# A change to a kernel

A Trainium2 kernel in Tile. Each change is traced through the code before it is run; then its result is given, and at the end why.

## The inputs

From the reference program:

~~~python
D_MODEL = 1024
BATCH = 1
SEQ = 512
DEPTH = 1
GRID_W = 64
CTX_LEN = 256
D_INNER = 2 * D_MODEL
HEAD_DIM = 64
N_HEADS = D_INNER // HEAD_DIM
N_GROUPS = 8
HPG = N_HEADS // N_GROUPS
D_STATE = 128
SSM_CONV = 4
SSM_PAD = (2, 1)
CHUNK = 128
D_CONF = D_MODEL
CONF_KERNEL = 31
CONF_PAD = (CONF_KERNEL // 2, CONF_KERNEL // 2)
EPS = 1e-6
GN = N_GROUPS * D_STATE
X_END = D_INNER
B_END = X_END + GN
C_END = B_END + GN
DT_END = C_END + 2 * N_HEADS
Z_END = DT_END + D_INNER
GLU_END = Z_END + 2 * D_CONF
CG_END = GLU_END + D_CONF
IN_COLS = CG_END + 2 * D_MODEL
kernel_name = 'hybrid_ssd_conformer_prefix_block'
_first_inputs = setup_inputs
_narrow_inputs = setup_inputs
~~~

The reference program's inputs, by name, type and shape:

~~~text
x: float32 [1, 512, 1024]
c: float32 [1, 1024]
ctx: float32 [1, 256, 1024]
c_ctx: float32 [1024]
w_mod: float32 [1, 1024, 3072]
b_mod: float32 [1, 3072]
norm_w: float32 [1, 1024]
w_in: float32 [1, 1024, 11328]
ssm_conv_w: float32 [1, 4, 4096]
ssm_conv_b: float32 [1, 4096]
dt_bias: float32 [1, 2, 32]
a_log: float32 [1, 2, 32]
d_skip: float32 [1, 32]
ssm_norm_w: float32 [1, 2048]
w_out_ssm: float32 [1, 2048, 1024]
conf_conv_w: float32 [1, 31, 1024]
conf_conv_b: float32 [1, 1024]
conf_ln_w: float32 [1, 1024]
conf_ln_b: float32 [1, 1024]
w_out_conf: float32 [1, 1024, 1024]
w_out: float32 [1, 1024, 1024]
final_norm_w: float32 [1024]
~~~

## The kernel

This version passes the check below. Parts that the changes do not touch are left out, as marked.

~~~python
from contextlib import ExitStack
import concourse.bass as bass
import concourse.tile as tile
from concourse import mybir
from concourse.masks import make_identity
from concourse._compat import with_exitstack
F32 = mybir.dt.float32
F32R = mybir.dt.float32r
AF = mybir.ActivationFunctionType
ALU = mybir.AluOpType
PSUM = bass.MemoryType.PSUM
DRAM = bass.MemoryType.DRAM
P = 128
D = 1024
KO = D // P
L = 512
LC = 256
LT = L + LC
NG = 8
R = 4
NCH = L // P
NCC = LC // P
EPS = 1e-6
GRID = 64
ROWS = L // GRID
TAPS = 31
UPAD = GRID + TAPS - 1
CW = L + LC + 6
CO = CW - 3
CX = L + 3
PACK = [
# ... lines 32 to 34 left out
OFF = {}
# ... lines 36 to 39 left out
NPACK = _o
OPEN = (("dt", 0), ("xs", 0), ("xs", 1))
LAB = 4
EARLY = {0: 0, 2: 1, 4: 2, 6: 3}
def block_order():
    order = [("dt", 0)]
    n2 = 0
    for g in range(NG):
        order += [("xs", 2 * g), ("xs", 2 * g + 1), ("B", g), ("C", g), ("z", 2 * g), ("z", 2 * g + 1)]
        if g in EARLY:
            order += [("gb", EARLY[g]), ("ga", EARLY[g])]
        else:
            order += [("g2", n2)]
            n2 += 1
    ne = len(EARLY)
    order += [("g2", n2), ("g2", n2 + 1)]
    n2 += 2
    for i in range(KO - ne):
        order += [("gb", ne + i), ("ga", ne + i), ("cg", 2 * i), ("cg", 2 * i + 1), ("g1", 2 * i), ("g1", 2 * i + 1)]
        if n2 + i < KO:
            order += [("g2", n2 + i)]
    for d in range(KO):
        order += [("ws0", d), ("mg", d), ("ws1", d)]
    for d in range(KO):
        order += [("wc", d), ("wo", d)]
    return order
ORDER = block_order()
@with_exitstack
def hybrid_block(ctx: ExitStack, tc: tile.TileContext, x, cx, pack, wmod, bgate, wall, fnw, out):
    nc = tc.nc
    V, S, T, G = nc.vector, nc.scalar, nc.tensor, nc.gpsimd
    const = ctx.enter_context(tc.tile_pool(name="const", bufs=1))
    dram = ctx.enter_context(tc.tile_pool(name="dram", bufs=1, space=DRAM))
    wpool = ctx.enter_context(tc.tile_pool(name="wpool", bufs=2))
    hx_stack = ExitStack()
    hpool = hx_stack.enter_context(tc.tile_pool(name="hpool", bufs=1, side="right"))
    pk = const.tile([P, NPACK], F32, name="pk")
    nc.sync.dma_start(out=pk, in_=pack)
    cwh = pk[:, OFF["confw"][0]:OFF["confw"][0] + OFF["confw"][1]].rearrange("p (k t) -> p k t", t=TAPS)
    V.tensor_scalar(cwh, cwh, 0.5, None, op0=ALU.mult)
    def pv(name):
        o, w = OFF[name]
        return pk[:, o:o + w]
    ident = const.tile([P, P], F32, name="ident")
    make_identity(nc, ident)
    tu = const.tile([P, P], F32, name="tu")
    tl = const.tile([P, P], F32, name="tl")
    ones = const.tile([P, P], F32, name="ones")
    G.memset(ones, 1.0)
    G.affine_select(out=tu, in_=ones, compare_op=ALU.is_ge, fill=0.0, base=0, pattern=[[1, P]], channel_multiplier=-1)
    G.affine_select(out=tl, in_=ones, compare_op=ALU.is_ge, fill=0.0, base=0, pattern=[[-1, P]], channel_multiplier=1)
    epsc = const.tile([P, 1], F32, name="epsc")
    G.memset(epsc, EPS)
    dtT = const.tile([P, 2, NCH + NCC, NG * R], F32, name="dtT")
    laN = const.tile([P, 2, NCH, NG * R], F32, name="laN")
    wend = const.tile([P, 2, NCH + NCC, NG * R], F32, name="wend")
    dec = const.tile([P, NCH - 1, 2, NG * R], F32, name="dec")
    ssq = const.tile([P, NG, NCH], F32, name="ssq")
    la_d = dram.tile([NCH, NG, 2 * R, P], F32, name="la_d")
    rs_d = dram.tile([NG, NCH, P], F32, name="rs_d")
    y_d = dram.tile([2 * NG, P, L], F32, name="y_d")
    cg_d = dram.tile([KO, P, L], F32, name="cg_d")
    cv_d = dram.tile([KO, P, L], F32, name="cv_d")
    m1d = dram.tile([KO, P, L], F32, name="m1_d")
    t2d = dram.tile([KO, P, L], F32, name="t2_d")
    scs = const.tile([P, KO, 2, 2], F32R, name="scs")
    wctr = [0]
    def follow(ins, prev):
        tc.add_manual_dep(ins.ins, prev.ins.name,
                          mybir.DependencyInfo(mybir.DependencyClass.NoSync, mybir.DependencyReason.DATA),
                          reason="activation table order")
    loaded = []
    def prefetch(pool=wpool, tag="raw", bufs=2, queue=nc.sync):
        i = wctr[0]
        wctr[0] += 1
        raw = pool.tile([P, KO * P], F32, name="raw", tag=tag, bufs=bufs)
        queue.dma_start(out=raw, in_=wall[i])
        loaded.append((ORDER[i], raw))
    def wraw(kind, idx, *where):
        if not loaded:
            prefetch(*where)
        what, raw = loaded.pop(0)
        assert what == (kind, idx), (what, kind, idx)
        return raw
    def wblock(kind, idx):
        raw = wraw(kind, idx).rearrange("p (k c) -> p k c", k=KO)
        hi = wpool.tile([P, KO, P], F32R, name="whi", tag="whi", bufs=3)
        lo = wpool.tile([P, KO, P], F32R, name="wlo", tag="wlo", bufs=3)
        with tc.high_priority():
            S.copy(hi, raw)
            V.tensor_sub(lo, raw, hi.bitcast(F32))
        return hi, lo
    def evac(dst, src):
        with tc.high_priority():
            S.copy(dst, src)
    def split(dst_hi, dst_lo, src):
        S.copy(dst_hi, src)
        V.tensor_sub(dst_lo, src, dst_hi.bitcast(F32))
    def log_exp_table(after):
        t = S.preload_act_table_set("natural_log_exp_and_others")
        follow(t, after)
        return t
    def rsqrt_small(pool, tag, v, scale, after=None):
        n = v.shape[1]
        m = pool.tile([P, n], F32, name=tag + "m", tag=tag + "m")
        V.tensor_scalar(m, v, scale, EPS, op0=ALU.mult, op1=ALU.add)
        r = pool.tile([P, n], F32, name=tag + "r", tag=tag + "r")
        i = S.activation(r, m, AF.Ln)
        if after is not None:
            follow(i, after)
        S.activation(r, r, AF.Exp, scale=-0.5)
        t = pool.tile([P, n], F32, name=tag + "t", tag=tag + "t")
        V.tensor_mul(t, r, r)
        V.tensor_mul(t, t, m)
        V.tensor_scalar(t, t, -0.5, 1.5, op0=ALU.mult, op1=ALU.add)
        V.tensor_mul(r, r, t)
        return r
    hx = [hpool.tile([P, KO, L], F32R, name=f"hx{i}") for i in range(2)]
    hc_stack = ExitStack()
    hcpool = hc_stack.enter_context(tc.tile_pool(name="hcpool", bufs=1, side="right"))
    hc = [hcpool.tile([P, KO, LC], F32R, name=f"hc{i}") for i in range(2)]
    pp = ctx.enter_context(tc.tile_pool(name="pp", bufs=1, space=PSUM, reuse_waits="tile"))
    pxt, pxn = ["px"], [0]
    def acc_tile():
        pxn[0] += 1
        tag = pxt[pxn[0] % len(pxt)]
        return pp.tile([P, L], F32, name="px", tag=tag, bufs=2 if tag == "px" else 1)
    taps, opened = [], {}
    def fill(n):
        while n > 0 and taps:
            try:
                next(taps[0])
                n -= 1
            except StopIteration:
                taps.pop(0)
    def conv_in(pool, pp, d):
        pb, _ = proj(pp, "gb", d)
        th = pool.tile([P, L], F32, name="th", tag="gt", bufs=GT[0])
# ... lines 178 to 181 left out
        up = pool.tile([P, ROWS, UPAD], F32, name="up", tag="up", bufs=2)
# ... lines 183 to 188 left out
    def conv_taps(pool, d, up, done):
        ac = [pool.tile([P, ROWS, GRID], F32, name=f"ac{i}", tag=f"ac{i}", bufs=AC[0]) for i in range(2)]
        S.activation(ac[0], up[:, :, 0:GRID], AF.Identity, scale=cwh[:, d, 0:1], bias=pv("confb")[:, d:d + 1])
        S.mul(ac[1], up[:, :, 1:1 + GRID], cwh[:, d, 1:2])
        for t in range(2, TAPS):
            a = ac[t % 2]
            V.scalar_tensor_tensor(out=a, in0=up[:, :, t:t + GRID], scalar=cwh[:, d, t:t + 1], in1=a, op0=ALU.mult, op1=ALU.add)
            if t % 2:
                yield
        V.tensor_add(ac[0], ac[0], ac[1])
        done(d, ac[0].rearrange("p r w -> p (r w)"))
    GT, AC = [1], [1]
    def proj(pool, kind, idx, with_ctx=False):
        if (kind, idx) in opened:
            return opened.pop((kind, idx))
        hi, lo = wblock(kind, idx)
        px = acc_tile()
        pc = None
        if with_ctx:
            pc = pool.tile([P, L], F32, name="pc", tag="pc", bufs=1)[:, 0:LC]
        for k in range(KO):
            first, last = k == 0, k == KO - 1
            T.matmul(px, hi[:, k, :], hx[0][:, k, :], start=first, stop=False)
            T.matmul(px, hi[:, k, :], hx[1][:, k, :], start=False, stop=False)
            if with_ctx:
                T.matmul(pc, hi[:, k, :], hc[0][:, k, :], start=first, stop=False)
                T.matmul(pc, hi[:, k, :], hc[1][:, k, :], start=False, stop=False)
            T.matmul(px, lo[:, k, :], hx[0][:, k, :], start=False, stop=last)
            if with_ctx:
                T.matmul(pc, lo[:, k, :], hc[0][:, k, :], start=False, stop=last)
        return px, pc
    with tc.tile_pool(name="st", bufs=1, reuse_waits="tile") as st:
        xt = st.tile([P, NCH, D], F32, name="xt")
        ct = st.tile([P, NCC, D], F32, name="ct")
        wms = []
        def load_mod(k):
            wm = st.tile([P, KO, 2 * P], F32, name="wm", tag="wm", bufs=4)
            nc.sync.dma_start(out=wm, in_=wmod[k].rearrange("p (k c) -> p k c", k=KO))
            wms.append(wm)
# ... lines 228 to 230 left out
        prefetch()
        load_mod(1)
        prefetch()
        nc.sync.dma_start(out=ct, in_=cx.rearrange("(t p) d -> p t d", p=P))
        load_mod(2)
        load_mod(3)
        sc = st.tile([P, KO, 2], F32, name="sc")
        table = S.activation(sc, pv("cT").rearrange("p (k two) -> p k two", two=2), AF.Silu)
        S.copy(scs[:, :, 0], sc)
        V.tensor_sub(scs[:, :, 1], sc, scs[:, :, 0].bitcast(F32))
        scf = st.tile([P, KO, 32], F32, name="scf")
        V.memset(scf, 0.0)
        V.tensor_copy(scf[:, :, 0:2], sc)
        sel = st.tile([P, 2], F32, name="sel")
        V.tensor_reduce(sel, ident.rearrange("p (j i) -> p i j", j=4)[:, 0:2, :], axis=mybir.AxisListType.X, op=ALU.add)
        table = log_exp_table(table)
        ss = st.tile([P, NCH + NCC], F32, name="ss")
        def square(t, src):
            if t % 2:
                junk = st.tile([P, D], F32, name="junkv", tag="junkv", bufs=1)
                V.scalar_tensor_tensor(out=junk, in0=src, scalar=1.0, in1=src, op0=ALU.mult, op1=ALU.mult, accum_out=ss[:, t:t + 1])
            else:
                junk = st.tile([P, D], F32, name="junk", tag="junk", bufs=1)
                S.activation(junk, src, AF.Square, accum_out=ss[:, t:t + 1])
        def normed(t, src, r):
            if t % 2:
                V.tensor_scalar(src, src, r, None, op0=ALU.mult)
            else:
                S.mul(src, src, r)
        for t in range(NCH):
            square(t, xt[:, t])
        rx = rsqrt_small(st, "rx", ss[:, 0:NCH], 1.0 / D, table)
        for t in range(NCH):
            normed(t, xt[:, t], rx[:, t:t + 1])
        for t in range(NCC):
            square(NCH + t, ct[:, t])
        rc = rsqrt_small(st, "rc", ss[:, NCH:], 1.0 / D, table)
        for t in range(NCC):
            normed(t, ct[:, t], rc[:, t:t + 1])
        grown = []
        for n, (kind, idx) in enumerate(OPEN):
            if n == 0:
                px = pp.tile([P, L], F32, name="px", tag="yd", bufs=1)
                two = pp.tile([P, 2, L], F32, name="pc2", tag="yo", bufs=1)
                pc = two[:, 0, 0:LC]
            else:
                px = acc_tile()
                pc = two[:, 1, 0:LC] if n == 2 else pp.tile([P, L], F32, name="pc", tag="pc", bufs=1)[:, 0:LC]
            opened[(kind, idx)] = (px, pc)
            grown.append((px, pc))
        parts = []
        for k in range(KO):
            wm = wms[k]
            mp = pp.tile([P, L], F32, name="mp", tag="m", bufs=2)
            for i in range(KO):
                j = i % 4
                T.matmul(mp[32 * j:32 * j + 32, 0:2 * P], scf[:, i], wm[:, i], start=(i < 4), stop=(i >= 4))
            if k + 4 < KO:
                load_mod(k + 4)
            ms = st.tile([P, 2 * P], F32, name="ms", tag="ms", bufs=2)
            V.tensor_copy(ms, mp[:, 0:2 * P])
            tp = mp[:, 2 * P:2 * P + 4].rearrange("p (s i) -> p s i", s=2)
            for s_ in range(2):
                T.matmul(tp[:, s_], ms[:, s_ * P:(s_ + 1) * P], sel, start=True, stop=True)
            md = st.tile([P, 2, 2], F32, name="md", tag="md", bufs=2)
            V.tensor_add(md, tp, pv("bmod").rearrange("p (s k) -> p s k", s=2)[:, :, k:k + 1].broadcast_to([P, 2, 2]))
            s1 = st.tile([P, 2], F32, name="s1", tag="s1", bufs=2)
            V.tensor_scalar(s1, md[:, 1], 1.0, pv("normw")[:, k:k + 1], op0=ALU.add, op1=ALU.mult)
            for which, srct, n, dst in ((0, xt, NCH, hx), (1, ct, NCC, hc)):
                hp = pp.tile([P, L], F32, name=f"hp{which}", tag="m", bufs=2)[:, 0:n * P]
                for t in range(n):
                    T.transpose(hp[:, t * P:(t + 1) * P], srct[:, t, k * P:(k + 1) * P], ident)
                hf = st.tile([P, n * P], F32, name=f"hf{which}", tag=f"hf{which}", bufs=2)
                if which:
                    V.tensor_scalar(hf, hp, s1[:, which:which + 1], md[:, 0, which:which + 1], op0=ALU.mult, op1=ALU.add)
                else:
                    S.activation(hf, hp, AF.Identity, scale=s1[:, which:which + 1], bias=md[:, 0, which:which + 1])
                split(dst[0][:, k, :], dst[1][:, k, :], hf)
                for n, (kind, idx) in enumerate(OPEN):
                    if n == len(parts):
                        parts.append(wblock(kind, idx))
                    hi, lo = parts[n]
                    into = grown[n][which]
                    first, last = k == 0, k == KO - 1
                    T.matmul(into, hi[:, k, :], dst[0][:, k, :], start=first, stop=False)
                    T.matmul(into, hi[:, k, :], dst[1][:, k, :], start=False, stop=False)
                    T.matmul(into, lo[:, k, :], dst[0][:, k, :], start=False, stop=last)
    if True:
        with tc.tile_pool(name="dtp", bufs=1, reuse_waits="tile") as dp:
            px, pc = proj(pp, "dt", 0, True)
            M2 = 64
            dr = dp.tile([M2, LT], F32, name="dr")
            S.activation(dr[:, 0:L], px[0:M2, :], AF.Identity, bias=pv("dtb")[0:M2, :])
            S.activation(dr[:, L:LT], pc[0:M2, :], AF.Identity, bias=pv("dtb")[0:M2, :])
            av = dp.tile([M2, 1], F32, name="av")
            S.activation(av, pv("alog")[0:M2, :], AF.Exp)
            na = dp.tile([M2, LT], F32, name="na")
            V.scalar_tensor_tensor(out=na, in0=dr, scalar=-1.0, in1=dr, op0=ALU.mult, op1=ALU.max)
            ee = dp.tile([M2, LT], F32, name="ee")
            S.activation(ee, na, AF.Exp, scale=-1.0)
            uu = dp.tile([M2, LT], F32, name="uu")
            V.tensor_scalar(uu, ee, 1.0, None, op0=ALU.add)
            lnu = dp.tile([M2, LT], F32, name="lnu")
# ... lines 334 to 336 left out
            dtv = dp.tile([M2, LT], F32, name="dtv")
            V.scalar_tensor_tensor(out=dtv, in0=dr, scalar=0.0, in1=lnu, op0=ALU.max, op1=ALU.add)
            da = dp.tile([M2, LT], F32, name="da")
            V.tensor_scalar(da, dtv, av, -1.0, op0=ALU.mult, op1=ALU.mult)
            daT = dp.tile([P, 2, NCH + NCC, NG * R], F32, name="daT")
            for src, dst in ((da, daT), (dtv, dtT)):
                tp = pp.tile([P, NCH + NCC, NG, 2, R], F32, name="tpd", tag="m", bufs=2)
# ... lines 344 to 347 left out
            sl = dp.tile([P, P], F32, name="sl")
            su = dp.tile([P, P], F32, name="su")
            V.tensor_sub(sl, ones, tu)
            V.tensor_sub(su, ones, tl)
            pl = pp.tile([P, 2, NCH, NG * R], F32, name="pl", tag="m", bufs=2)
# ... lines 353 to 355 left out
            lt = pp.tile([M2, L], F32, name="lt", tag="m", bufs=2)
            laP = dp.tile([P, NCH, NG, 2, R], F32, name="laP")
# ... lines 358 to 361 left out
            lts = dp.tile([M2, L], F32, name="lts")
            V.tensor_copy(lts, lt)
            nc.sync.dma_start(out=la_d.rearrange("c g j l -> (g j) c l"), in_=lts.rearrange("p (c l) -> p c l", l=P))
            pr = pp.tile([P, 2, NCH + NCC, NG * R], F32, name="pr", tag="m", bufs=2)
            T.matmul(pr[:, 0], sl, daT[:, 0], start=True, stop=True)
            T.matmul(pr[:, 1], su, daT[:, 1], start=True, stop=True)
            pt = pp.tile([P, 2, NCH + NCC, NG * R], F32, name="pt", tag="m", bufs=2)
# ... lines 369 to 377 left out
        with tc.tile_pool(name="sp", bufs=1, reuse_waits="tile") as sp:
            def conv(px, pc, j, name, bufs):
                n = L + 3 if pc is None else CW
                pad = sp.tile([P, CW], F32, name="pad", tag="pad", bufs=2)
# ... lines 382 to 390 left out
                acc = sp.tile([P, L if pc is None else CO], F32, name=name, tag=name, bufs=bufs)
# ... lines 392 to 398 left out
            def squares():
                while later:
                    g_, z_ = later.pop(0)
                    sq = pp.tile([P, NCH], F32, name="sq", tag="m", bufs=2)
                    V.tensor_add(z_[0], z_[0], z_[1])
                    for c in range(NCH):
                        T.matmul(sq[:, c:c + 1], z_[0][:, c * P:(c + 1) * P], ones[:, 0:1], start=True, stop=True)
                    V.tensor_copy(ssq[:, g_], sq)
            def gate2(n):
                px, _ = proj(pp, "g2", n)
                t2 = sp.tile([P, L], F32, name="t2", tag="gt", bufs=1)
                evac(t2, px)
                follow(S.activation(t2, t2, AF.Tanh, scale=0.5), last)
                nc.scalar.dma_start(out=t2d[n], in_=t2)
            for g in range(NG):
                h0 = g * R
                xs = []
                xtok = sp.tile([P, NCH + NCC, 2, P], F32, name="xtok", tag="xtok", bufs=2)
                btok = sp.tile([P, NCH + NCC, P], F32, name="btok", tag="btok", bufs=1)
                def tokens(a, dst):
                    tp = pp.tile([P, NCH, P], F32, name="tpx", tag="m", bufs=2)
                    for c in range(NCH):
                        T.transpose(tp[:, c], a[:, c * P:(c + 1) * P], ident)
                    S.copy(dst[0], tp)
                    tp = pp.tile([P, NCC, P], F32, name="tpc", tag="m", bufs=2)
                    for c in range(NCC):
                        T.transpose(tp[:, c], a[:, CX + c * P:CX + (c + 1) * P], ident)
                    S.copy(dst[1], tp)
# ... lines 427 to 434 left out
                el = sp.tile([P, 2, 2, L], F32, name="el", tag="el", bufs=1)
                es, las = [], []
                for c in range(NCH):
                    la = sp.tile([P, 2, R, P], F32, name="la", tag="la", bufs=LAB)
                    nc.sync.dma_start(out=la, in_=la_d[c, g].rearrange("j l -> (j l)").unsqueeze(0).broadcast_to([P, 2 * R * P]).rearrange("p (d r l) -> p d r l", d=2, r=R))
                    e = sp.tile([P, R, P], F32, name="e", tag="e", bufs=4)
# ... lines 441 to 458 left out
                for t in range(2):
                    px, _ = proj(pp, "z", 2 * g + t)
                    z = sp.tile([P, L], F32, name="z", tag="z", bufs=2)
# ... lines 462 to 471 left out
                def xw(c, d0, d1):
                    nd = d1 - d0
                    w = sp.tile([P, nd, R, 64], F32, name=f"xw{nd}", tag=f"xw{nd}", bufs=3 if nd == 1 else 2)
                    V.tensor_mul(
                        w,
                        xtok[:, c].rearrange("p t (h q) -> p (t h) q", h=2).unsqueeze(1).broadcast_to([P, nd, R, 64]),
                        wend[:, d0:d1, c, h0:h0 + R].unsqueeze(3).broadcast_to([P, nd, R, 64]))
                    return w
                sts = []
                cp = pp.tile([P, 2, R, 64], F32, name="cp", tag="m", bufs=2)
# ... lines 482 to 484 left out
                s0 = sp.tile([P, 2, R, 64], F32, name="s0", tag="st0", bufs=1)
                evac(s0, cp)
                sts.append(s0)
                for i in range(NCH - 1):
                    cp = pp.tile([P, 2, R, 64], F32, name="cp", tag="m", bufs=2)
                    for d, c in ((0, i), (1, NCH - 1 - i)):
                        w = xw(c, d, d + 1)
                        T.matmul(cp[:, d], btok[:, c], w[:, 0], start=True, stop=True)
                    sn = sp.tile([P, 2, R, 64], F32, name="sn", tag=f"st{i + 1}", bufs=1)
# ... lines 494 to 497 left out
                sps = pp.tile([P, NCH, P], F32, name="sps", tag="m", bufs=2)
                for c in range(NCH):
                    T.matmul(sps[:, c], bt[:, c * P:(c + 1) * P], cT[:, c * P:(c + 1) * P], start=True, stop=True)
                slm = sp.tile([P, NCH, P], F32, name="slm", tag="slm", bufs=1)
                sum_ = sp.tile([P, NCH, P], F32, name="sum_", tag="sum", bufs=1)
# ... lines 503 to 505 left out
                for c in range(NCH):
                    e = es[c]
                    tm = sp.tile([P, R, P], F32, name="tm", tag="tm", bufs=2)
# ... lines 509 to 515 left out
                for t in range(2):
                    yd = pp.tile([P, L], F32, name="yd", tag="yd", bufs=1)
# ... lines 518 to 522 left out
                    yo = pp.tile([P, 2, L], F32, name="yo", tag="yo", bufs=1)
                    for c in range(NCH):
                        cs = slice(c * P, (c + 1) * P)
                        for d in range(2):
                            i = c if d == 0 else NCH - 1 - c
                            T.matmul(yo[:, d, cs], sts[i][:, d, 2 * t:2 * t + 2].rearrange("p h q -> p (h q)"),
                                     cT[:, cs], start=True, stop=True)
                    y = sp.tile([P, L], F32, name="y", tag="y", bufs=2)
# ... lines 531 to 548 left out
        lnp = ln_stack.enter_context(tc.tile_pool(name="lnp", bufs=1, reuse_waits="tile"))
        ln = lnp.tile([P, NCH, D], F32, name="ln")
        bst = lnp.tile([P, NCH, 2, 6], F32, name="bst")
        ypool_stack = ExitStack()
        yp = ypool_stack.enter_context(tc.tile_pool(name="yp", bufs=1, reuse_waits="tile"))
        yhi = yp.tile([P, 2 * NG, L], F32R, name="yhi")
        ylo = yp.tile([P, 2 * NG, L], F32R, name="ylo")
        def gemm3(ps, d, rhi, rlo, between):
            i = 0
            for kind in ("ws0", "ws1"):
                hi, lo = wblock(kind, d)
                for k in range(KO):
                    T.matmul(ps, hi[:, k, :], rhi[:, i], start=(i == 0), stop=False)
                    T.matmul(ps, hi[:, k, :], rlo[:, i], start=False, stop=False)
                    T.matmul(ps, lo[:, k, :], rhi[:, i], start=False, stop=(i == 2 * KO - 1))
                    i += 1
                if kind == "ws0":
                    between()
        GT[0], AC[0] = 2, 2
        ready = []
        def to_tokens_all():
            while ready:
                to_tokens(*ready.pop(0))
        def to_tokens(d, a):
            tp = pp.tile([P, NCH, P], F32, name="tpl", tag="m", bufs=2)
            for t in range(NCH):
                T.transpose(tp[:, t], a[:, t * P:(t + 1) * P], ident)
            S.copy(ln[:, :, d * P:(d + 1) * P], tp)
            if d % 4 == 3:
                for t in range(NCH):
                    V.bn_stats(out=bst[:, t, d // 4], in_=ln[:, t, (d // 4) * 512:(d // 4 + 1) * 512])
        t1 = yp.tile([P, KO, L], F32, name="t1")
        ne = len(EARLY)
        for i in range(KO - ne):
            up, _ = conv_in(yp, pp, ne + i)
            taps.append(conv_taps(yp, ne + i, up, lambda d, a: ready.append((d, a))))
            if i == 0:
                    rs = rsqrt_small(yp, "rg", ssq.rearrange("p g c -> p (g c)"), 1.0 / 256)
                    tp = pp.tile([NG * NCH, P], F32, name="tpr", tag="m", bufs=2)
                    T.transpose(tp, rs, ident)
                    rsT = yp.tile([NG * NCH, P], F32, name="rsT")
                    V.tensor_copy(rsT, tp)
                    nc.sync.dma_start(out=rs_d.rearrange("g c l -> (g c) l"), in_=rsT)
                    for g in range(NG):
                        rb = yp.tile([P, L], F32, name="rb", tag="rb", bufs=2)
                        nc.scalar.dma_start(out=rb, in_=rs_d[g].rearrange("c l -> (c l)").unsqueeze(0).broadcast_to([P, L]))
                        for t in range(2):
                            jj = 2 * g + t
                            yl = yp.tile([P, L], F32, name="yl", tag="yl", bufs=2)
# ... lines 598 to 600 left out
            for k in (2 * i, 2 * i + 1):
                pg, _ = proj(pp, "cg", k)
                zc = yp.tile([P, L], F32, name="zc", tag="gt", bufs=GT[0])
# ... lines 604 to 610 left out
            if n2 + i < KO:
                pg, _ = proj(pp, "g2", n2 + i)
                t2 = yp.tile([P, L], F32, name="t2", tag="gt", bufs=GT[0])
                S.activation(t2, pg, AF.Tanh, scale=0.5)
                nc.scalar.dma_start(out=t2d[n2 + i], in_=t2)
            if i < ne:
                cr = yp.tile([P, L], F32, name="cr", tag="cr", bufs=1)
# ... lines 618 to 622 left out
        vp = ctx.enter_context(tc.tile_pool(name="vp", bufs=1, side="right", reuse_waits="tile"))
        vhi = vp.tile([P, KO, L], F32R, name="vhi")
        vlo = vp.tile([P, KO, L], F32R, name="vlo")
        gp = ctx.enter_context(tc.tile_pool(name="gp", bufs=1, side="right", reuse_waits="tile"))
        gb = gp.tile([P, 2, 512], F32, name="gb")
        gr = gp.tile([3, 2, 512], F32, name="gr")
        nc.scalar.dma_start(out=gr[2:3], in_=bgate.rearrange("o (n c) -> o n c", n=2))
        half = gp.tile([3, P], F32, name="half")
        G.memset(half, 0.5)
        gps = [pp.tile([2, 512], F32, name=f"gps{n}", tag="px", bufs=2) for n in range(2)]
        def gate(i):
            hi, lo = wblock("mg", i)
            for part in (hi, lo):
                for n in range(2):
                    T.matmul(gps[n], scs[:, i, :, 0], part[:, 4 * n:4 * n + 4].rearrange("p k c -> p (k c)"),
                             start=(i == 0 and part is hi), stop=(i == KO - 1 and part is lo))
        for d in range(KO):
            po = pp.tile([P, 2, L], F32, name="po", tag="yo", bufs=1)[:, 0] if d % 2 else pp.tile([P, L], F32, name="po", tag="yd", bufs=1)
            gemm3(po, d, yhi, ylo, lambda: gate(d))
            if d == 0:
                to_tokens_all()
                mv = yp.tile([P, NCH, 2], F32, name="mv")
# ... lines 645 to 649 left out
            if 2 <= d <= 5:
                for k in (2 * d - 4, 2 * d - 3):
                    zc = yp.tile([P, L], F32, name="zcl", tag="cr", bufs=1)
                    nc.scalar.dma_start(out=zc, in_=cg_d[k])
                    tp = pp.tile([P, NCH, P], F32, name="tpb", tag="m", bufs=2)
                    for t in range(NCH):
                        T.transpose(tp[:, t], ln[:, t, k * P:(k + 1) * P], ident)
                    sv = yp.tile([P, L], F32, name="sv", tag="gt", bufs=GT[0])
# ... lines 658 to 663 left out
        for n in range(2):
            V.tensor_copy(gr[0:2, n], gps[n])
            gbp = pp.tile([P, 512], F32, name="gbp", tag="m", bufs=2)
            T.matmul(gbp, half, gr[:, n], start=True, stop=True)
            V.tensor_copy(gb[:, n], gbp)
        ypool_stack.close()
        ln_stack.close()
    with tc.tile_pool(name="fp", bufs=1, reuse_waits="tile") as fp:
        fnb = fp.tile([P, D], F32, name="fnb")
        nc.scalar.dma_start(out=fnb, in_=fnw.broadcast_to([P, D]))
        wh = fp.tile([P, KO, D], F32R, name="wh")
        wl = fp.tile([P, KO, D], F32R, name="wl")
        mhi = fp.tile([P, KO, L], F32R, name="mhi")
        mlo = fp.tile([P, KO, L], F32R, name="mlo")
        for d in range(KO):
# ... lines 679 to 687 left out
            t2 = fp.tile([P, L], F32, name="t2", tag="t2", bufs=1)
            nc.scalar.dma_start(out=t2, in_=t2d[d])
            m1 = fp.tile([P, L], F32, name="m1b", tag="m1b", bufs=1)
            nc.scalar.dma_start(out=m1, in_=m1d[d])
            mg = fp.tile([P, L], F32, name="mg", tag="mg", bufs=1)
# ... lines 693 to 695 left out
        table = log_exp_table(last)
        for t in range(NCH):
            cs = slice(t * P, (t + 1) * P)
            xr = fp.tile([P, D], F32, name="xr", tag="xr", bufs=1)
            nc.scalar.dma_start(out=xr, in_=x[cs, :])
            o = fp.tile([P, D], F32, name="o", tag="o", bufs=2)
            parts = ((0, 512), (512, 512)) if t < NCH - 1 else ((0, 512), (512, 256), (768, 256))
            s2 = fp.tile([P, len(parts)], F32, name="s2", tag=f"s2{len(parts)}", bufs=2)
# ... lines 704 to 712 left out
            sm = fp.tile([P, 1], F32, name="sm", tag="sm", bufs=2)
# ... lines 714 to 724 left out
    xe, be, ce, de = 2048, 3072, 4096, 4160
# ... lines 726 to 730 left out
    def cols(w, i):
        return w[:, i * P:(i + 1) * P].reshape(KO, P, P).transpose(1, 0, 2).reshape(P, KO * P)
    for n, (kind, i) in enumerate(ORDER):
        if kind == "dt":
            wall[n] = cols(dtw, 0)
        elif kind in base:
            b = base[kind]
            wall[n] = cols(w_in[:, b + i * P:b + (i + 1) * P], 0)
        elif kind in ("ws0", "ws1"):
# ... lines 740 to 747 left out
    def chan(v):
        return v.reshape(-1, P).T
    def chan2(w):
        t, ch = w.shape
        return w.T.reshape(ch // P, P, t).transpose(1, 0, 2).reshape(P, -1)
    def small(v):
        p = v[0].reshape(2, 8, 4).transpose(1, 0, 2).reshape(64, 1)
        return np.concatenate([p, np.zeros((64, 1), v.dtype)], axis=0)
    cT = np.stack([chan(f["c"][0]), chan(f["c_ctx"])], axis=2).reshape(P, -1)
    parts = {
        "cT": cT, "normw": chan(f["norm_w"][0]), "convw": chan2(f["ssm_conv_w"][0]), "convb": chan(f["ssm_conv_b"][0]),
        "confw": chan2(f["conf_conv_w"][0]), "confb": chan(f["conf_conv_b"][0]), "lnw": chan(f["conf_ln_w"][0]),
        "lnb": chan(f["conf_ln_b"][0]), "snw": chan(f["ssm_norm_w"][0]), "dsk": chan(np.repeat(f["d_skip"][0], 64)),
        "bmod": chan(f["b_mod"][0][:2 * D]), "dtb": small(f["dt_bias"]), "alog": small(f["a_log"]),
    }
    pack = np.concatenate([parts[n] for n, _ in PACK], axis=1)
    wm = f["w_mod"][0]
# ... lines 765 to 769 left out
def kernel(**inputs):
# ... lines 771 to 775 left out
    args = [nc.dram_tensor(f"in_{k}", a.shape, mybir.dt.from_np(a.dtype), kind="ExternalInput").ap()
            for k, a in arrays.items()]
    o = nc.dram_tensor("out_0", (L, D), F32, kind="ExternalOutput").ap()
# ... lines 779 to 783 left out
~~~

## The check

Each version is built for the chip and then run in the instruction-level simulator with its race detector on. The run must end, and the outputs must be finite and agree with the reference within bounds. A version can fail by a data race, a semaphore race, a deadlock, NaN or inf, wrong values, a read of memory that it has not written, or a refusal by the build. The simulator fills memory that was never written with NaN and refuses most reads of bytes that still belong to an earlier tile. Tile gives a tile its slot at its first write; tiles of one tag take their slots in the order in which the code first writes them, while other ready work may be reordered; a deadlock over slots is found when the kernel is built. The race detector takes semaphore waits and drains, with what follows from them, as order. Queue order serves between TensorE's matmuls and transposes, except in the row-tile case below; on another engine it does not order a compute instruction's write after an earlier compute instruction's read, whatever the distance. It also counts as data races, when nothing orders them, two engines on one PSUM bank and 32-partition quadrant, reads included; two matmuls from different row tiles of one tiling mode into one bank and quadrant; and two Pool instructions in which different Q7 cores both read or both write the same 16 partitions, the cores being counted from each operand's start partition. A wait on an engine's compute instruction covers its earlier compute instructions. Most reads of SBUF or PSUM bytes last written under another tensor's name are refused, padding included.

## Change 1, to the kernel above

~~~diff
--- before.py
+++ after.py
@@ -25,6 +25,7 @@
 ROWS = L // GRID
 TAPS = 31
 UPAD = GRID + TAPS - 1
+LPAD, RPAD = 48, 56
 CW = L + LC + 6
 CO = CW - 3
 CX = L + 3
@@ -38,7 +39,6 @@
     OFF[_n] = (_o, _w)
     _o += _w
 NPACK = _o
-OPEN = (("dt", 0), ("xs", 0), ("xs", 1))
 LAB = 4
 EARLY = {0: 0, 2: 1, 4: 2, 6: 3}
 def block_order():
@@ -70,7 +70,8 @@
     V, S, T, G = nc.vector, nc.scalar, nc.tensor, nc.gpsimd
     const = ctx.enter_context(tc.tile_pool(name="const", bufs=1))
     dram = ctx.enter_context(tc.tile_pool(name="dram", bufs=1, space=DRAM))
-    wpool = ctx.enter_context(tc.tile_pool(name="wpool", bufs=2))
+    rpad = ctx.enter_context(tc.tile_pool(name="rpool", bufs=1, side="right")).tile([P, RPAD], F32, name="rpad")
+    G.memset(rpad[:, 0:1], 0.0)
     hx_stack = ExitStack()
     hpool = hx_stack.enter_context(tc.tile_pool(name="hpool", bufs=1, side="right"))
     pk = const.tile([P, NPACK], F32, name="pk")
@@ -102,7 +103,10 @@
     cv_d = dram.tile([KO, P, L], F32, name="cv_d")
     m1d = dram.tile([KO, P, L], F32, name="m1_d")
     t2d = dram.tile([KO, P, L], F32, name="t2_d")
-    scs = const.tile([P, KO, 2, 2], F32R, name="scs")
+    scg = const.tile([P, KO], F32, name="scg")
+    lpad = const.tile([P, LPAD], F32, name="lpad")
+    G.memset(lpad[:, 0:1], 0.0)
+    wpool = ctx.enter_context(tc.tile_pool(name="wpool", bufs=2))
     wctr = [0]
     def follow(ins, prev):
         tc.add_manual_dep(ins.ins, prev.ins.name,
@@ -122,6 +126,13 @@
         assert what == (kind, idx), (what, kind, idx)
         return raw
     def wblock(kind, idx):
+        if kind == "dt":
+            raw = wraw(kind, idx).rearrange("p (k c) -> p k c", k=KO)[:, :, 0:64]
+            both = wpool.tile([P, KO, P], F32R, name="whi", tag="whi", bufs=3)
+            with tc.high_priority():
+                S.copy(both[:, :, 0:64], raw)
+                V.tensor_sub(both[:, :, 64:128], raw, both[:, :, 0:64].bitcast(F32))
+            return both, None
         raw = wraw(kind, idx).rearrange("p (k c) -> p k c", k=KO)
         hi = wpool.tile([P, KO, P], F32R, name="whi", tag="whi", bufs=3)
         lo = wpool.tile([P, KO, P], F32R, name="wlo", tag="wlo", bufs=3)
@@ -198,6 +209,18 @@
         V.tensor_add(ac[0], ac[0], ac[1])
         done(d, ac[0].rearrange("p r w -> p (r w)"))
     GT, AC = [1], [1]
+    def products(px, pc, hi, lo, k):
+        first, last = k == 0, k == KO - 1
+        ins = [T.matmul(px, hi[:, k, :], hx[0][:, k, :], start=first, stop=False),
+               T.matmul(px, hi[:, k, :], hx[1][:, k, :], start=False, stop=last and lo is None)]
+        if pc is not None:
+            ins += [T.matmul(pc, hi[:, k, :], hc[0][:, k, :], start=first, stop=False),
+                    T.matmul(pc, hi[:, k, :], hc[1][:, k, :], start=False, stop=last and lo is None)]
+        if lo is not None:
+            ins.append(T.matmul(px, lo[:, k, :], hx[0][:, k, :], start=False, stop=last))
+            if pc is not None:
+                ins.append(T.matmul(pc, lo[:, k, :], hc[0][:, k, :], start=False, stop=last))
+        return ins
     def proj(pool, kind, idx, with_ctx=False):
         if (kind, idx) in opened:
             return opened.pop((kind, idx))
@@ -207,37 +230,29 @@
         if with_ctx:
             pc = pool.tile([P, L], F32, name="pc", tag="pc", bufs=1)[:, 0:LC]
         for k in range(KO):
-            first, last = k == 0, k == KO - 1
-            T.matmul(px, hi[:, k, :], hx[0][:, k, :], start=first, stop=False)
-            T.matmul(px, hi[:, k, :], hx[1][:, k, :], start=False, stop=False)
-            if with_ctx:
-                T.matmul(pc, hi[:, k, :], hc[0][:, k, :], start=first, stop=False)
-                T.matmul(pc, hi[:, k, :], hc[1][:, k, :], start=False, stop=False)
-            T.matmul(px, lo[:, k, :], hx[0][:, k, :], start=False, stop=last)
-            if with_ctx:
-                T.matmul(pc, lo[:, k, :], hc[0][:, k, :], start=False, stop=last)
+            products(px, pc, hi, lo, k)
         return px, pc
     with tc.tile_pool(name="st", bufs=1, reuse_waits="tile") as st:
         xt = st.tile([P, NCH, D], F32, name="xt")
         ct = st.tile([P, NCC, D], F32, name="ct")
         wms = []
         def load_mod(k):
-            wm = st.tile([P, KO, 2 * P], F32, name="wm", tag="wm", bufs=4)
+            wm = st.tile([P, KO, 2 * P], F32, name="wm", tag="wm", bufs=KO)
             nc.sync.dma_start(out=wm, in_=wmod[k].rearrange("p (k c) -> p k c", k=KO))
             wms.append(wm)
         for t in range(NCH):
             nc.sync.dma_start(out=xt[:, t], in_=x[t * P:(t + 1) * P, :])
         load_mod(0)
-        prefetch()
+        nc.sync.dma_start(out=ct, in_=cx.rearrange("(t p) d -> p t d", p=P))
         load_mod(1)
         prefetch()
-        nc.sync.dma_start(out=ct, in_=cx.rearrange("(t p) d -> p t d", p=P))
         load_mod(2)
-        load_mod(3)
+        prefetch()
+        for k in range(3, KO):
+            load_mod(k)
         sc = st.tile([P, KO, 2], F32, name="sc")
         table = S.activation(sc, pv("cT").rearrange("p (k two) -> p k two", two=2), AF.Silu)
-        S.copy(scs[:, :, 0], sc)
-        V.tensor_sub(scs[:, :, 1], sc, scs[:, :, 0].bitcast(F32))
+        V.tensor_copy(scg, sc[:, :, 0])
         scf = st.tile([P, KO, 32], F32, name="scf")
         V.memset(scf, 0.0)
         V.tensor_copy(scf[:, :, 0:2], sc)
@@ -257,71 +272,89 @@
                 V.tensor_scalar(src, src, r, None, op0=ALU.mult)
             else:
                 S.mul(src, src, r)
-        for t in range(NCH):
-            square(t, xt[:, t])
-        rx = rsqrt_small(st, "rx", ss[:, 0:NCH], 1.0 / D, table)
-        for t in range(NCH):
-            normed(t, xt[:, t], rx[:, t:t + 1])
-        for t in range(NCC):
-            square(NCH + t, ct[:, t])
-        rc = rsqrt_small(st, "rc", ss[:, NCH:], 1.0 / D, table)
-        for t in range(NCC):
-            normed(t, ct[:, t], rc[:, t:t + 1])
-        grown = []
-        for n, (kind, idx) in enumerate(OPEN):
-            if n == 0:
-                px = pp.tile([P, L], F32, name="px", tag="yd", bufs=1)
-                two = pp.tile([P, 2, L], F32, name="pc2", tag="yo", bufs=1)
-                pc = two[:, 0, 0:LC]
-            else:
-                px = acc_tile()
-                pc = two[:, 1, 0:LC] if n == 2 else pp.tile([P, L], F32, name="pc", tag="pc", bufs=1)[:, 0:LC]
-            opened[(kind, idx)] = (px, pc)
-            grown.append((px, pc))
-        parts = []
-        for k in range(KO):
-            wm = wms[k]
+        with tc.high_priority():
+            for t in range(NCH):
+                square(t, xt[:, t])
+            rx = rsqrt_small(st, "rx", ss[:, 0:NCH], 1.0 / D, table)
+            for t in range(NCH):
+                normed(t, xt[:, t], rx[:, t:t + 1])
+            for t in range(NCC):
+                square(NCH + t, ct[:, t])
+            rc = rsqrt_small(st, "rc", ss[:, NCH:], 1.0 / D, table)
+            for t in range(NCC):
+                normed(t, ct[:, t], rc[:, t:t + 1])
+        tail = [None]
+        def chain(ins):
+            if tail[0] is not None:
+                follow(ins, tail[0])
+            tail[0] = ins
+        dtx = pp.tile([P, L], F32, name="px", tag="yd", bufs=1)
+        dtc = pp.tile([P, 2, L], F32, name="pc", tag="yo", bufs=1)[:, 0, 0:LC]
+        xsx = acc_tile()
+        xsc = pp.tile([P, L], F32, name="pc", tag="pc", bufs=1)[:, 0:LC]
+        opened[("dt", 0)], opened[("xs", 0)] = (dtx, dtc), (xsx, xsc)
+        mods = {}
+        def sums(k):
             mp = pp.tile([P, L], F32, name="mp", tag="m", bufs=2)
             for i in range(KO):
                 j = i % 4
-                T.matmul(mp[32 * j:32 * j + 32, 0:2 * P], scf[:, i], wm[:, i], start=(i < 4), stop=(i >= 4))
-            if k + 4 < KO:
-                load_mod(k + 4)
+                chain(T.matmul(mp[32 * j:32 * j + 32, 0:2 * P], scf[:, i], wms[k][:, i], start=(i < 4), stop=(i >= 4)))
             ms = st.tile([P, 2 * P], F32, name="ms", tag="ms", bufs=2)
             V.tensor_copy(ms, mp[:, 0:2 * P])
-            tp = mp[:, 2 * P:2 * P + 4].rearrange("p (s i) -> p s i", s=2)
+            mods[k] = mp[:, 2 * P:2 * P + 4].rearrange("p (s i) -> p s i", s=2), ms
+        def tokens_of(k):
+            hp = []
+            for which, srct, n in ((0, xt, NCH), (1, ct, NCC)):
+                h_ = pp.tile([P, L], F32, name=f"hp{which}", tag=("px", "m")[which], bufs=2)[:, 0:n * P]
+                for t in range(n):
+                    chain(T.transpose(h_[:, t * P:(t + 1) * P], srct[:, t, k * P:(k + 1) * P], ident))
+                hp.append(h_)
+            return hp
+        def modulated(k):
+            tp, ms = mods.pop(k)
             for s_ in range(2):
-                T.matmul(tp[:, s_], ms[:, s_ * P:(s_ + 1) * P], sel, start=True, stop=True)
+                chain(T.matmul(tp[:, s_], ms[:, s_ * P:(s_ + 1) * P], sel, start=True, stop=True))
             md = st.tile([P, 2, 2], F32, name="md", tag="md", bufs=2)
             V.tensor_add(md, tp, pv("bmod").rearrange("p (s k) -> p s k", s=2)[:, :, k:k + 1].broadcast_to([P, 2, 2]))
             s1 = st.tile([P, 2], F32, name="s1", tag="s1", bufs=2)
             V.tensor_scalar(s1, md[:, 1], 1.0, pv("normw")[:, k:k + 1], op0=ALU.add, op1=ALU.mult)
-            for which, srct, n, dst in ((0, xt, NCH, hx), (1, ct, NCC, hc)):
-                hp = pp.tile([P, L], F32, name=f"hp{which}", tag="m", bufs=2)[:, 0:n * P]
-                for t in range(n):
-                    T.transpose(hp[:, t * P:(t + 1) * P], srct[:, t, k * P:(k + 1) * P], ident)
+            hp = tokens_of(k)
+            for which, n, dst in ((0, NCH, hx), (1, NCC, hc)):
                 hf = st.tile([P, n * P], F32, name=f"hf{which}", tag=f"hf{which}", bufs=2)
                 if which:
-                    V.tensor_scalar(hf, hp, s1[:, which:which + 1], md[:, 0, which:which + 1], op0=ALU.mult, op1=ALU.add)
+                    V.tensor_scalar(hf, hp[which], s1[:, which:which + 1], md[:, 0, which:which + 1], op0=ALU.mult, op1=ALU.add)
                 else:
-                    S.activation(hf, hp, AF.Identity, scale=s1[:, which:which + 1], bias=md[:, 0, which:which + 1])
+                    S.activation(hf, hp[which], AF.Identity, scale=s1[:, which:which + 1], bias=md[:, 0, which:which + 1])
                 split(dst[0][:, k, :], dst[1][:, k, :], hf)
-                for n, (kind, idx) in enumerate(OPEN):
-                    if n == len(parts):
-                        parts.append(wblock(kind, idx))
-                    hi, lo = parts[n]
-                    into = grown[n][which]
-                    first, last = k == 0, k == KO - 1
-                    T.matmul(into, hi[:, k, :], dst[0][:, k, :], start=first, stop=False)
-                    T.matmul(into, hi[:, k, :], dst[1][:, k, :], start=False, stop=False)
-                    T.matmul(into, lo[:, k, :], dst[0][:, k, :], start=False, stop=last)
+        parts = []
+        def grow(k):
+            if not parts:
+                parts.extend([(wblock("dt", 0), dtx, dtc), (wblock("xs", 0), xsx, xsc)])
+            for (hi, lo), into_x, into_c in parts:
+                for ins in products(into_x, into_c, hi, lo, k):
+                    chain(ins)
+        sums(0)
+        sums(1)
+        with tc.high_priority():
+            modulated(0)
+        for k in range(KO):
+            if k + 2 < KO:
+                sums(k + 2)
+            if k + 1 < KO:
+                modulated(k + 1)
+            grow(k)
+            if k == 0:
+                prefetch()
     if True:
         with tc.tile_pool(name="dtp", bufs=1, reuse_waits="tile") as dp:
             px, pc = proj(pp, "dt", 0, True)
             M2 = 64
             dr = dp.tile([M2, LT], F32, name="dr")
-            S.activation(dr[:, 0:L], px[0:M2, :], AF.Identity, bias=pv("dtb")[0:M2, :])
-            S.activation(dr[:, L:LT], pc[0:M2, :], AF.Identity, bias=pv("dtb")[0:M2, :])
+            dl = dp.tile([M2, LT], F32, name="dl")
+            S.copy(dl[:, 0:L], px[M2:P, :])
+            S.copy(dl[:, L:LT], pc[M2:P, :])
+            V.scalar_tensor_tensor(out=dr[:, 0:L], in0=px[0:M2, :], scalar=pv("dtb")[0:M2, :], in1=dl[:, 0:L], op0=ALU.add, op1=ALU.add)
+            V.scalar_tensor_tensor(out=dr[:, L:LT], in0=pc[0:M2, :], scalar=pv("dtb")[0:M2, :], in1=dl[:, L:LT], op0=ALU.add, op1=ALU.add)
             av = dp.tile([M2, 1], F32, name="av")
             S.activation(av, pv("alog")[0:M2, :], AF.Exp)
             na = dp.tile([M2, LT], F32, name="na")
@@ -478,7 +511,7 @@
                         wend[:, d0:d1, c, h0:h0 + R].unsqueeze(3).broadcast_to([P, nd, R, 64]))
                     return w
                 sts = []
-                cp = pp.tile([P, 2, R, 64], F32, name="cp", tag="m", bufs=2)
+                cp = pp.tile([P, 2, L], F32, name="cp", tag="yo", bufs=1)[:, 0].rearrange("p (d r q) -> p d r q", d=2, r=R)
                 for i in range(NCC):
                     w = xw(NCH + i, 0, 2)
                     T.matmul(cp, btok[:, NCH + i], w, start=(i == 0), stop=(i == NCC - 1))
@@ -489,7 +522,7 @@
                     cp = pp.tile([P, 2, R, 64], F32, name="cp", tag="m", bufs=2)
                     for d, c in ((0, i), (1, NCH - 1 - i)):
                         w = xw(c, d, d + 1)
-                        T.matmul(cp[:, d], btok[:, c], w[:, 0], start=True, stop=True)
+                        last_cp = T.matmul(cp[:, d], btok[:, c], w[:, 0], start=True, stop=True)
                     sn = sp.tile([P, 2, R, 64], F32, name="sn", tag=f"st{i + 1}", bufs=1)
                     V.tensor_mul(sn, sts[-1], dec[:, i, :, h0:h0 + R].unsqueeze(3).broadcast_to([P, 2, R, 64]))
                     with tc.high_priority():
@@ -525,8 +558,8 @@
                         cs = slice(c * P, (c + 1) * P)
                         for d in range(2):
                             i = c if d == 0 else NCH - 1 - c
-                            T.matmul(yo[:, d, cs], sts[i][:, d, 2 * t:2 * t + 2].rearrange("p h q -> p (h q)"),
-                                     cT[:, cs], start=True, stop=True)
+                            follow(T.matmul(yo[:, d, cs], sts[i][:, d, 2 * t:2 * t + 2].rearrange("p h q -> p (h q)"),
+                                            cT[:, cs], start=True, stop=True), last_cp)
                     y = sp.tile([P, L], F32, name="y", tag="y", bufs=2)
                     jj = 2 * g + t
                     V.scalar_tensor_tensor(out=y, in0=xs[t][:, 0:L], scalar=pv("dsk")[:, jj:jj + 1], in1=yd, op0=ALU.mult, op1=ALU.add)
@@ -548,7 +581,7 @@
         ln_stack = ExitStack()
         lnp = ln_stack.enter_context(tc.tile_pool(name="lnp", bufs=1, reuse_waits="tile"))
         ln = lnp.tile([P, NCH, D], F32, name="ln")
-        bst = lnp.tile([P, NCH, 2, 6], F32, name="bst")
+        bst = lnp.tile([P, 128], F32, name="bst")[:, 0:NCH * 12].rearrange("p (t h s) -> p t h s", h=2, s=6)
         ypool_stack = ExitStack()
         yp = ypool_stack.enter_context(tc.tile_pool(name="yp", bufs=1, reuse_waits="tile"))
         yhi = yp.tile([P, 2 * NG, L], F32R, name="yhi")
@@ -625,17 +658,13 @@
         vlo = vp.tile([P, KO, L], F32R, name="vlo")
         gp = ctx.enter_context(tc.tile_pool(name="gp", bufs=1, side="right", reuse_waits="tile"))
         gb = gp.tile([P, 2, 512], F32, name="gb")
-        gr = gp.tile([3, 2, 512], F32, name="gr")
-        nc.scalar.dma_start(out=gr[2:3], in_=bgate.rearrange("o (n c) -> o n c", n=2))
-        half = gp.tile([3, P], F32, name="half")
-        G.memset(half, 0.5)
-        gps = [pp.tile([2, 512], F32, name=f"gps{n}", tag="px", bufs=2) for n in range(2)]
+        ga = gp.tile([P, 2, 512], F32, name="ga")
+        G.memset(ga, 0.0)
+        nc.scalar.dma_start(out=ga[0:1], in_=bgate.rearrange("o (n c) -> o n c", n=2))
         def gate(i):
-            hi, lo = wblock("mg", i)
-            for part in (hi, lo):
-                for n in range(2):
-                    T.matmul(gps[n], scs[:, i, :, 0], part[:, 4 * n:4 * n + 4].rearrange("p k c -> p (k c)"),
-                             start=(i == 0 and part is hi), stop=(i == KO - 1 and part is lo))
+            raw = wraw("mg", i)
+            V.scalar_tensor_tensor(out=ga.rearrange("p n c -> p (n c)"), in0=raw, scalar=scg[:, i:i + 1],
+                                   in1=ga.rearrange("p n c -> p (n c)"), op0=ALU.mult, op1=ALU.add)
         for d in range(KO):
             po = pp.tile([P, 2, L], F32, name="po", tag="yo", bufs=1)[:, 0] if d % 2 else pp.tile([P, L], F32, name="po", tag="yd", bufs=1)
             gemm3(po, d, yhi, ylo, lambda: gate(d))
@@ -649,7 +678,7 @@
                     V.tensor_scalar(ln[:, t], ln[:, t], mv[:, t, 0:1], rl[:, t:t + 1], op0=ALU.subtract, op1=ALU.mult)
             if 2 <= d <= 5:
                 for k in (2 * d - 4, 2 * d - 3):
-                    zc = yp.tile([P, L], F32, name="zcl", tag="cr", bufs=1)
+                    zc = yp.tile([P, L], F32, name="zcl", tag="yl", bufs=2)
                     nc.scalar.dma_start(out=zc, in_=cg_d[k])
                     tp = pp.tile([P, NCH, P], F32, name="tpb", tag="m", bufs=2)
                     for t in range(NCH):
@@ -662,19 +691,17 @@
                 V.scalar_tensor_tensor(out=t1[:, d], in0=t1[:, d], scalar=1.0, in1=po, op0=ALU.add, op1=ALU.mult)
             nc.scalar.dma_start(out=m1d[d], in_=t1[:, d])
         for n in range(2):
-            V.tensor_copy(gr[0:2, n], gps[n])
             gbp = pp.tile([P, 512], F32, name="gbp", tag="m", bufs=2)
-            T.matmul(gbp, half, gr[:, n], start=True, stop=True)
-            V.tensor_copy(gb[:, n], gbp)
+            T.matmul(gbp, ones, ga[:, n], start=True, stop=True)
+            V.tensor_scalar(gb[:, n], gbp, 0.5, None, op0=ALU.mult)
         ypool_stack.close()
         ln_stack.close()
     with tc.tile_pool(name="fp", bufs=1, reuse_waits="tile") as fp:
-        fnb = fp.tile([P, D], F32, name="fnb")
-        nc.scalar.dma_start(out=fnb, in_=fnw.broadcast_to([P, D]))
         wh = fp.tile([P, KO, D], F32R, name="wh")
         wl = fp.tile([P, KO, D], F32R, name="wl")
         mhi = fp.tile([P, KO, L], F32R, name="mhi")
         mlo = fp.tile([P, KO, L], F32R, name="mlo")
+        fnb = fp.tile([P, D], F32, name="fnb")
         for d in range(KO):
             po = acc_tile()
             hi, lo = wblock("wc", d)
@@ -685,14 +712,16 @@
                 T.matmul(po, hi[:, k, :], vhi[:, k], start=(k == 0), stop=False)
                 T.matmul(po, hi[:, k, :], vlo[:, k], start=False, stop=False)
                 T.matmul(po, lo[:, k, :], vhi[:, k], start=False, stop=(k == KO - 1))
-            t2 = fp.tile([P, L], F32, name="t2", tag="t2", bufs=1)
+            t2 = fp.tile([P, L], F32, name="t2", tag="t2", bufs=2)
             nc.scalar.dma_start(out=t2, in_=t2d[d])
             m1 = fp.tile([P, L], F32, name="m1b", tag="m1b", bufs=1)
             nc.scalar.dma_start(out=m1, in_=m1d[d])
-            mg = fp.tile([P, L], F32, name="mg", tag="mg", bufs=1)
+            mg = t2
             V.scalar_tensor_tensor(out=mg, in0=t2, scalar=1.0, in1=po, op0=ALU.add, op1=ALU.mult)
             V.tensor_add(mg, mg, m1)
             split(mhi[:, d], mlo[:, d], mg)
+            if d == 4:
+                nc.sync.dma_start(out=fnb, in_=fnw.broadcast_to([P, D]))
         table = log_exp_table(last)
         for t in range(NCH):
             cs = slice(t * P, (t + 1) * P)
@@ -700,7 +729,7 @@
             nc.scalar.dma_start(out=xr, in_=x[cs, :])
             o = fp.tile([P, D], F32, name="o", tag="o", bufs=2)
             parts = ((0, 512), (512, 512)) if t < NCH - 1 else ((0, 512), (512, 256), (768, 256))
-            s2 = fp.tile([P, len(parts)], F32, name="s2", tag=f"s2{len(parts)}", bufs=2)
+            s2 = fp.tile([P, 3], F32, name="s2", tag="s2", bufs=2)[:, 0:len(parts)]
             for n, (c0, cn) in enumerate(parts):
                 ns = slice(c0, c0 + cn)
                 po = acc_tile()[:, 0:cn]
~~~

### Trace

1. The hunks, in order.
   - Constants `LPAD, RPAD = 48, 56`; `OPEN` removed.
   - New right-side pool `rpool` with `rpad` (224 B); `wpool` is opened later; `scs` is replaced by `scg` [P,8]; new `lpad` (192 B).
   - `wblock("dt")` packs hi into columns 0:64 and lo into 64:128 of one `whi` tile and returns `None` for lo.
   - `products` is factored out of `proj`.
   - `st`: `wm` goes from 4 to 8 buffers, the DMA order changes, and `scg` is copied from `sc`.
   - The opening loop becomes `sums`, `modulated`, `grow`, with TensorE chained by `follow`; `hp0` moves to tag "px"; xs 1 is no longer opened early.
   - dt stage: new `dl`, sum of two partition halves.
   - `sp`: the first `cp` moves to tag "yo"; `yo` matmuls follow `last_cp`.
   - `bst` becomes a view of [P,128].
   - The gate sum moves from TensorE to VectorE in `ga`; `zcl` moves to tag "yl"; `gb` comes from a `ones` matmul.
   - `fp`: `fnb` is later, `t2` has 2 buffers, `mg = t2`, `s2` is a slice of [P,3].

2. Weight order. `ORDER` begins dt 0, xs 0, xs 1. The two `prefetch()` calls load entries 0 and 1. `grow(0)` pops both in that order, so the assert holds. The `prefetch()` after `grow(0)` loads entry 2, and `proj(…,"xs",1,…)` pops it. Tag "raw" has two slots; the third raw waits only for the split of dt or xs 0, already written in code. The `acc_tile` count is unchanged too: one for xs 0 and one inside `proj` for xs 1.

3. PSUM banks. px 2, yd 1, yo 2, pc 1 and m 2 give 8. Could `xsx`, created first, and `hp0` lock each other in "px"? Slots go by first write. `hp0(0)` is written in `modulated(0)`, `hp0(1)` in `modulated(1)`, and `xsx` in `grow(0)`. `hp0(0)` is freed by `S.activation(hf, hp[which], …)`, so `xsx` takes that slot. From then on `hp0(2)` to `hp0(7)` pass through the other slot, each freed by its own `hf`. Slots come from a free pool, so `hp0(3)` does not wait for `xsx`. After the loop xs 1 takes the slot of `hp0(7)`. No cycle.

4. Tag "m", two slots. `sums(0)` and `sums(1)` fill both. `modulated(0)` writes `tp` inside mp0, and `V.tensor_add(md, tp, …)` is its last reader. `hp1(0)` then takes that slot, is read by `hf1`, and mp2 takes it. Middle trip k=3: `sums(5)` needs the slot of `hp1(3)`, whose reader needs `s1(3)` and `md(3)`; `modulated(4)` frees mp4 before `hp1(4)`. Last trip k=7: only `grow(7)`. The chain order on TensorE is the code order, and no reader in front of a slot needs a later matmul. The high priority on `modulated(0)` cannot pass the chain edge to `sums(1)`.

5. The two-buffer `ms`, `md` and `s1`. ms0 and ms1 live together; ms2 is written in `sums(2)`, after the readers of ms0 in `modulated(0)`. `md(2)` comes after the readers of `md(0)`. Closed.

6. Accumulation bits. `dtx` is in yd, `dtc` in bank 0 of yo, `xsx` in px and `xsc` in pc: four different banks, so no `start` clears another open group. In mp the `sel` matmuls start over the whole bank, but only after the eight `sums` matmuls; the bits are then cleared, not the data, and `ms` was copied before because `tp` needs `ms`. Each column tile j starts at i=j and adds at i=j+4, in its own quadrant. The counts are right.

7. dt arithmetic. Rows 0:64 hold hi·(hx0+hx1), rows 64:128 lo·(hx0+hx1). With lo `None`, the second product stops the group. `S.copy(dl[:, 0:L], px[M2:P, :])` reads PSUM from partition 64 and writes SBUF from 0; both starts are quadrant boundaries, and 64 rows fit. Is the VectorE add legal? `in0` is its only PSUM tensor, `dl` and the pointer scalar are in SBUF. The result is (px + dtb) + dl, the old value plus a small lo·lo term. `dl` is fully written: 0:512 and 512:768. VectorE waits for ScalarE through `dl`, so the shared px bank is not read by both at once.

8. Could high priority spoil the activation table? `Ln` follows `table`, which follows Silu. `Square` is not tied to either; the Trainium skill's ScalarE page says cheap filler functions are in every set, and the back end places a load before any activation that needs one. Values do not depend on that order.

9. First `cp` in "yo". 2·4·64 = 512 fills bank 0 exactly. For g=0 the slot is freed by the `dl` and `dr` reads of `dtc`. `evac(s0, cp)` frees it for `yo` of t=0, then t=1, then the next g. The edge from `last_cp` to `yo` agrees with the code order, and `last_cp` uses tag "m", whose earlier tiles do not need the `yo` of the same group. No cycle.

10. Gate. `G.memset(ga, 0.0)` writes all 128 rows, then the DMA puts the bias in row 0; Tile orders that overlap. Each `gate(i)` adds raw·`scg[:, i]`, raw being [P,1024] like the flattened `ga`, in place element by element. The matmul with `ones` sums 128 rows including the bias once, and 0.5 is applied at evacuation. The old code computed 0.5·(hi sum + lo sum + bias): equal. `scg` takes column 0 of the pair, the same one as `scs[:, i, :, 0]`. `wraw("mg", i)` sits between ws0 and ws1 as in `ORDER`.

11. Space in `st`. xt 16, ct 8, wm 64, scf 1, junks 8, ms 2, hf 6: about 105 KiB. hx and hc take 48, wpool 32, const about 9.1: about 195 KiB against about 208. It fits.

12. Space with `yp`, `vp` and `gp` open, in bytes. const about 9,344, wpool 32,768, ln and bst 16,896, yhi, ylo and t1 81,920, rb, yl and gt 12,288, up 6,016, ac 8,192, cr 2,048, small ones about 1,050, vhi and vlo 32,768, gb and ga 8,192, rpad 224. The sum is about 211,700 against about 212,800. The change adds 320 (bst), about 96 to 128 (const) and 224 (rpad), and drops `half` with 512: a net growth of 128 to 160. It fits by the printed tiles, with about 1.1 KiB left. Unseen lines of `conv_in` could add a tag. In `sp` the growth is some 350 bytes, and the total cannot be formed.

13. Correction to step 12: `zcl` moves to "yl" with the same [P,L] shape, so that tag does not grow. Its earlier tiles belong to the norm loop and all have their readers before. `bst` is read only in the 48 viewed columns; `bn_stats` fills them for t 0 to 3 and both halves.

14. `fp`. `mg = t2` is updated in place and read by `split`; two buffers cover the next DMA. `fnb` is written at d == 4, and its readers belong to the closing loop after all eight d. `s2` for two parts is a [P,2] slice, so column 2 is not in it. `mg` with 2 KiB is dropped and t2 gains 2 KiB: no growth. `rpad` and `lpad` are written in one column and never read.

15. Weighing. No step reached a certain fault. The riskiest new access is `hp0` sharing "px" with the long-lived `xsx`; it closes by the first-write order and the release at `S.activation(hf, hp[which], …)`. Behind it come the tight space beside `gp` and the partition shift in `S.copy(dl…)`. The forecast is that the version passes.

Verdict before the run: it passes the check (chance of passing: 84 in 100).

### Result

The version passed the check.

## Why change 1 passed

A near version deadlocked:

~~~text
DeadlockException: Deadlock detected!
Tile hp1_221 (needed by I-222, InstMatmult from kernel.py::310) is waiting for a slot of tag 'm' of pool 'pp' (bufs=2); all of that tag's slots are held by mp_194, mp_205.
Tile whi_768 (needed by I-770, InstTensorCopy from kernel.py::140) is waiting for a slot of tag 'whi' (without tag= or offset=, a tile's tag is its name) of pool 'wpool' (bufs=3); all of that tag's slots are held by whi_271, whi_274, whi_645.
Tile raw_907 (needed by I-908, InstDMACopy from kernel.py::120) is waiting for a slot of tag 'raw' (without tag= or offset=, a tile's tag is its name) of pool 'wpool' (bufs=2); all of that tag's slots are held by raw_766, raw_844.
[cut]
~~~

From that version to this one:

~~~diff
--- before.py
+++ after.py
@@ -311,5 +311,5 @@
                 hp.append(h_)
             return hp
-        def modulated(k, hp):
+        def modulated(k):
             tp, ms = mods.pop(k)
             for s_ in range(2):
@@ -319,4 +319,5 @@
             s1 = st.tile([P, 2], F32, name="s1", tag="s1", bufs=2)
             V.tensor_scalar(s1, md[:, 1], 1.0, pv("normw")[:, k:k + 1], op0=ALU.add, op1=ALU.mult)
+            hp = tokens_of(k)
             for which, n, dst in ((0, NCH, hx), (1, NCC, hc)):
                 hf = st.tile([P, n * P], F32, name=f"hf{which}", tag=f"hf{which}", bufs=2)
@@ -336,10 +337,10 @@
         sums(1)
         with tc.high_priority():
-            modulated(0, tokens_of(0))
+            modulated(0)
         for k in range(KO):
             if k + 2 < KO:
                 sums(k + 2)
             if k + 1 < KO:
-                modulated(k + 1, tokens_of(k + 1))
+                modulated(k + 1)
             grow(k)
             if k == 0:
@@ -522,5 +523,5 @@
                     for d, c in ((0, i), (1, NCH - 1 - i)):
                         w = xw(c, d, d + 1)
-                        T.matmul(cp[:, d], btok[:, c], w[:, 0], start=True, stop=True)
+                        last_cp = T.matmul(cp[:, d], btok[:, c], w[:, 0], start=True, stop=True)
                     sn = sp.tile([P, 2, R, 64], F32, name="sn", tag=f"st{i + 1}", bufs=1)
                     V.tensor_mul(sn, sts[-1], dec[:, i, :, h0:h0 + R].unsqueeze(3).broadcast_to([P, 2, R, 64]))
@@ -558,6 +559,6 @@
                         for d in range(2):
                             i = c if d == 0 else NCH - 1 - c
-                            T.matmul(yo[:, d, cs], sts[i][:, d, 2 * t:2 * t + 2].rearrange("p h q -> p (h q)"),
-                                     cT[:, cs], start=True, stop=True)
+                            follow(T.matmul(yo[:, d, cs], sts[i][:, d, 2 * t:2 * t + 2].rearrange("p h q -> p (h q)"),
+                                            cT[:, cs], start=True, stop=True), last_cp)
                     y = sp.tile([P, L], F32, name="y", tag="y", bufs=2)
                     jj = 2 * g + t
~~~

The tightest place is tag 'm', with two slots. `sums(0)` and `sums(1)` fill both with `mp` tiles before `modulated(0)` runs. The last reader of `mp` is `V.tensor_add(md, tp, …)`, because `tp` is a view of `mp` written by the two `sel` matmuls. `hp1` also uses 'm'.

In the passing version `hp = tokens_of(k)` stands after that add. Every `hp1` matmul therefore follows the `sel` matmuls in the `chain` order, and the add can release `mp` first.

The near version called `modulated(0, tokens_of(0))`. Python evaluates the argument first, so the transposes into `hp1` were chained ahead of the `sel` matmuls. `hp1` needed an 'm' slot, both slots needed the add, and the add needed matmuls chained behind `hp1`. The message names this: `hp1_221`, needed by I-222, waits for slots held by `mp_194, mp_205`. That these are the first two `mp` tiles is likely from the code. The waits of `whi_768` and `raw_907` are likely consequences. The diff also adds the `last_cp` edges on the `yo` matmuls; no printed line of the message names a `yo` tile, and those edges do not touch the `hp1` wait.

The slot rule is the check's: a slot is taken at first write, in code order within a tag. The release rule follows from the readers, and the `follow` edges fix the TensorE order. Nothing reached a chip from the near version.

The trace in hindsight. The forecast was right. Step 4 decided it: it put `V.tensor_add(md, tp, …)` before `hp1(0)` and followed the slots through k=3, which is the order that the near version broke. Step 15 ranked the `hp0`/`xsx` sharing of "px" as riskiest; the near version's run points to 'm'.

One number is loose. Step 12: "some 350 bytes" in `sp`; the printed tiles give 96 (`lpad` 192, `scg` 32, less `scs` 128) plus 224 for `rpad`, so 320.

Step 2 (the later `proj` of xs 1), step 9 (the readers of the 'm' `cp` tiles) and step 12 (tags in `conv_in`) rested on left-out lines. The pass settles that slots and space suffice at build.

To carry over. When a TensorE chain fixes the order and two tile kinds share a two-slot PSUM tag, check that the last reader of at least one held tile needs no matmul chained behind the first write of the tile that waits; a helper call passed as an argument runs before the body.
